# A change to a kernel

A Trainium2 kernel in raw Bass. Each change is traced through the code before it is run; then its result is given, and at the end why.

## The inputs

From the reference program:

~~~python
D_MODEL = 1024
BATCH = 1
SEQ = 256
DEPTH = 1
DEC_BATCH = 8
DEC_SEQ = 8
PAST_LEN = 2048
PAGE_SIZE = 128
M_HEADS = 4
M_V = (2 * D_MODEL) // M_HEADS
M_QK = M_V // 2
M_QK_W = M_HEADS * M_QK
M_V_W = M_HEADS * M_V
S_INNER = 2 * D_MODEL
S_HEADDIM = 64
S_HEADS = S_INNER // S_HEADDIM
S_GROUPS = 4
S_HPG = S_HEADS // S_GROUPS
S_STATE = 128
S_CONV_CH = S_INNER + 2 * S_GROUPS * S_STATE
CONV_W = 4
D_FF = 2816
CHUNK = 128
EPS = 1e-6
N_MOD = 9
SPLITS = (M_QK_W, M_QK_W, M_V_W, M_V_W, M_HEADS, M_HEADS, S_INNER, S_CONV_CH, S_HEADS, D_MODEL, D_MODEL)
IN_W = 2 * M_QK_W + 2 * M_V_W + 2 * M_HEADS + S_INNER + S_CONV_CH + S_HEADS + 2 * D_MODEL
kernel_name = 'hybrid_mlstm_ssd_macaron_adaln_step'
~~~

The reference program's inputs, by name, type and shape:

~~~text
x_prompt: float32 [1, 256, 1024]
x_sample: float32 [8, 8, 1024]
c_prompt: float32 [1, 1024]
c_sample: float32 [8, 1024]
state_mlstm_C: float32 [1, 8, 4, 256, 512]
state_mlstm_n: float32 [1, 8, 4, 256]
state_mlstm_m: float32 [1, 8, 4]
state_mlstm_conv: float32 [1, 8, 3, 2048]
state_ssm: float32 [1, 8, 32, 64, 128]
state_ssm_conv: float32 [1, 8, 3, 3072]
ada_w: float32 [1, 1024, 9216]
ada_b: float32 [1, 9216]
norm_ff1: float32 [1, 1024]
ff1_w1: float32 [1, 1024, 2816]
ff1_w3: float32 [1, 1024, 2816]
ff1_w2: float32 [1, 2816, 1024]
norm_mix: float32 [1, 1024]
w_in: float32 [1, 1024, 13352]
m_conv_w: float32 [1, 4, 2048]
m_conv_b: float32 [1, 2048]
m_if_b: float32 [1, 8]
m_head_g: float32 [1, 2048]
w_pa: float32 [1, 2048, 1024]
s_conv_w: float32 [1, 4, 3072]
s_conv_b: float32 [1, 3072]
s_dt_bias: float32 [1, 32]
s_A_log: float32 [1, 32]
s_D: float32 [1, 32]
s_norm_g: float32 [1, 2048]
w_pb: float32 [1, 2048, 1024]
w_out: float32 [1, 1024, 1024]
norm_ff2: float32 [1, 1024]
ff2_w1: float32 [1, 1024, 2816]
ff2_w3: float32 [1, 1024, 2816]
ff2_w2: float32 [1, 2816, 1024]
final_norm: float32 [1024]
~~~

## The kernel

This version passes the check below. Parts that the changes do not touch are left out, as marked.

~~~python
import concourse.bass as bass
from concourse import mybir
from contextlib import ExitStack
FP32 = mybir.dt.float32
F32R = mybir.dt.float32r
ACT = mybir.ActivationFunctionType
ALU = mybir.AluOpType
AX = mybir.AxisListType
D = 1024
TP, SB, ST = 256, 8, 8
TS = SB * ST
T = TP + TS
KD = D // 128
DFF = 2816
KF = DFF // 128
NSEQ = 1 + SB
NMOD = 9
MH, DV, DK = 4, 512, 256
SH, SG, SN = 32, 4, 128
# ... lines 20 to 26 left out
SLOTS = 4
# ... lines 28 to 33 left out
ADA_HEAD = (4, 5, 6, 7, 0, 1, 2, 3)
FRONT = (("ada", 4), ("ada", 5), ("ada", 6), ("ada", 7), ("up1", 0), ("up1", 1), ("ada", 0), ("ada", 1), ("up1", 2), ("ada", 2), ("ada", 3), ("up1", 3))
FRONT_EARLY = 4
# ... lines 37 to 46 stand in the diff
TILES_BEFORE = (0, 8, 16)
ROW_UNITS = (("v", 0), ("v", 1), ("v", 2), ("v", 3), ("mo", 0), ("mo", 1))
HEAD_UNITS = tuple(tuple([("v", 4 * h + 4 + i) for i in range(4)] + [("mo", 2 * h + 2), ("mo", 2 * h + 3)]) for h in range(MH - 1)) + \
    (tuple(("mo", 8 + i) for i in range(8)),)
PA_ORDER = (0, 2, 4, 6, 1, 3, 5, 7) + tuple(range(8, 16))
PART_ORDER = (0, 2, 4, 1, 3, 5) + tuple(range(6, 16))
STEP_SLOTS = (1, 2, 4, 5)
TURN_SLOTS = ({}, {3: 0, 4: 1, 5: 2}, {0: 3, 3: 4, 4: 5, 5: 6}, {0: 7, 3: 8, 4: 9, 5: 10, 6: 11})
EARLY = {name: [(name, 0), (name, 1)] for name in ("qk", "up2")}
CONV_AT = {0: (), 1: (), 2: (0,), 3: (1,), 4: (2,), 5: (3, 4), 6: (5,), 7: (6, 7)}
XBC_FIRST = tuple(range(16, 24)) + tuple(range(4))
# ... lines 58 to 70 stand in the diff
    return ROWS_BEFORE[norm] + LOW_AT[norm][kc]
class Unit:
    def __init__(self, name, q, tiles, parts, kc, split):
        self.name, self.q, self.kc, self.split = name, q, kc, split
        self.own, self.part = divmod(q, parts)
        self.parts, self.opens, self.closes = parts, self.part == 0, self.part == parts - 1
        self.rows = range(self.part * kc, (self.part + 1) * kc)
class Stream:
    SHAPES = {
        "ada": (NMOD * D // 256, 1, KD, 1, False), "up1": (2 * KF, 1, KD, 2, True), "down1": (KD, 2, KF // 2, 1, True),
        "qk": (16, 1, KD, 2, True), "v": (16, 1, KD, 2, True), "mo": (16, 1, KD, 2, True), "pa": (KD, 2, 8, 2, True),
# ... lines 82 to 86 left out
    def __init__(self, order):
        self.units, self.panels, self.split_units, self.at = [], [], [], {}
        panel_at, bank_at = {}, {}
        bank, uses = 3, [0] * 4
        self.left_by, slot_of, panels_in, kept = {}, {}, [[] for _ in range(SLOTS)], False
        for name, q in order:
            tiles, parts, kc, per_panel, split = self.SHAPES[name]
            u = Unit(name, q, tiles, parts, kc, split)
            u.n, u.done = len(self.units), len(self.units) + 1
            u.j, u.new_panel = q % per_panel, q % per_panel == 0
            if u.new_panel:
                panel_at[name, q // per_panel] = len(self.panels)
                self.panels.append([])
            u.panel = panel_at[name, q // per_panel]
            self.panels[u.panel].append(u)
            if u.new_panel:
                if (name, q) == KEPT_FROM:
                    self.kept_slot = min(range(SLOTS), key=lambda s: panels_in[s][-1])
# ... lines 105 to 112 stand in the diff
                    slot_of[u.panel] = slot, 16 * len(panels_in[slot])
                if (name, q) == KEPT_TO:
                    kept = False
            u.slot, u.arrivals = slot_of[u.panel]
            u.width, u.chunks = (256, kc) if parts == 1 else (128, kc * per_panel)
# ... lines 118 to 126 stand in the diff
                uses[bank] += 1
            u.bank, u.uses = bank_at[name, u.own]
            u.freed = u.uses + 1
            u.uses_after = tuple(uses)
            self.at[name, q] = u
            self.units.append(u)
    def of(self, name):
        return [u for u in self.units if u.name == name]
    def range(self, first, last):
        return self.units[self.at[first].n:self.at[last].n + 1]
# ... lines 137 to 147 left out
def unit_order():
    order = list(FRONT)
    for q in range(FRONT_EARLY, 2 * KF):
        order.append(("up1", q))
        order += [("ada", a) for a in ADA_AFTER_UP.get(q, ())]
    for q in range(2 * KD):
        order.append(("down1", q))
        order += [("ada", a) for a in ADA_AFTER_DOWN.get(q, ())]
    order += [("qk", q) for q in range(16)] + list(ROW_UNITS) + [u for head in HEAD_UNITS for u in head]
    order += [("pa", q) for q in PA_ORDER]
    order += [("xbc", q) for q in XBC_FIRST]
    order += [u for phase in PHASE_UNITS for u in phase_order(phase)] + four_each(TAIL_UNITS)
    order += [("pb", q) for q in PART_ORDER]
    order += [("out", q) for q in range(KD)]
    for q in range(2 * KF):
# ... lines 163 to 168 stand in the diff
        self.eng, self.sem, self.n = eng, sem, 0
    def link(self, ins):
# ... lines 171 to 177 left out
def build(nc, io, out):
    st = Stream(unit_order())
    units = st.units
    ctx = ExitStack()
    with ctx:
        def sb(name, shape, dtype=FP32):
            return ctx.enter_context(nc.sbuf_tensor(name, shape, dtype))
        def sem(name):
            return ctx.enter_context(nc.semaphore(name))
# ... lines 187 to 203 left out
        par = sb("par", [128, 336])
        mod = sb("mod", [128, NMOD * KD, NSEQ])
# ... lines 206 to 225 left out
        c_t = sb("c_t", [128, 96])
# ... lines 227 to 265 left out
        def part(off, *shape):
            n = 1
            for s in shape:
                n *= s
            used[0] = max(used[0], off + n)
            assert off + n <= ARENA, off + n
            v = arena[:, off:off + n]
            if len(shape) == 2:
                v = v.rearrange("p (a b) -> p a b", b=shape[1])
            if len(shape) == 3:
                v = v.rearrange("p (a b c) -> p a b c", b=shape[1], c=shape[2])
            return v
# ... lines 278 to 285 left out
        cum_rows = rounded("cum_rows", 14592, 448)
        gate_hi = rounded("gate_hi", 19712, KD * 40)[:, :].rearrange("p (k g) -> p k g", g=40)
# ... lines 288 to 299 stand in the diff
        xg_s = [part(0, KD, TS), part(19200, KD, TS), part(10240, KD, TS)]
        bias_row = part(23552, 256)
        mod_row = [part(23040 + 256 * r, 256) for r in range(2)]
        y_rows = part(0, 3, D)
# ... lines 304 to 346 left out
        banks = [ctx.enter_context(nc.psum_tensor(f"bank{b}", [128, 512], FP32)) for b in range(4)]
        aux4 = ctx.enter_context(nc.psum_tensor("aux4", [128, 4, 512], FP32))
        aux = [aux4[:, b, :] for b in range(4)]
        slot_in = [sem(f"slot_in{s}") for s in range(SLOTS)]
        unit_done = sem("unit_done")
        bank_free = [sem(f"bank_free{b}") for b in range(4)]
        names = """c_in x_in packs_in late_in idents_made front_turned front_read old_sent4 old_sent5 x_turned x_read
            hist_turned hist_read mod_turned mod_read hi_done lo_done sq_ready sumsq_done root_ready inverse_ready u_hi_ready u_lo_ready res_done
# ... lines 355 to 360 left out
            ph_mm ph_copied hmask_ready ht_mm ht_read up_mm up_done yi_mm yi_read yi_tr yi_add gsq_ready gss_done
            grs_ready rr_ready rr_mm gnorm_high gate_open gnorm_done sq_summed xr_ready us_ready yw_ready y_turned y_first y_done y_done_v rowsum_done y_out small_made rows_rooted pad_zero merged act_chain dve_chain pool_chain shift_mm early_put early_made gain_made""".split()
# ... lines 363 to 369 stand in the diff
        tail_sent = [sem(f"tail_sent{h}") for h in range(2)]
        prompt_sent = sem("prompt_sent")
# ... lines 372 to 447 left out
        def four(ap):
            return ap.rearrange("p (t n) -> p t n", n=SN)
        def place(u):
            return u.own if u.name == "qk" else 16 + (u.own + 8) % 24
        def phase_units(gr):
            return [st.at[name, q] for name, q in phase_order(PHASE_UNITS[gr])]
        def tail_units():
# ... lines 455 to 464 stand in the diff
            return w[:, :, u.j * 128:(u.j + 1) * 128] if u.parts == 1 else w[:, u.j * u.kc:(u.j + 1) * u.kc, :]
        def bank_of(u):
            return banks[u.bank][:, 0:T]
# ... lines 468 to 471 left out
        def _(sp_):
            sp_.dma_start(c_rows[0:1, :], io["c_prompt"]).then_inc(S["c_in"], 16)
            sp_.dma_start(c_rows[1:9, :], io["c_sample"]).then_inc(S["c_in"], 16)
            sp_.dma_start(x_rows[:, 0:2, :], io["x_prompt"][0].rearrange("(c p) d -> p c d", p=128)).then_inc(S["x_in"], 16)
            sp_.dma_start(x_rows[0:64, 2, :], io["x_sample"].rearrange("b t d -> (b t) d")).then_inc(S["x_in"], 16)
            def late_parameters():
# ... lines 478 to 489 left out
                with nc.allow_non_contiguous_dma(reason="a few parameter columns"):
                    for dst, src in rows:
                        sp_.dma_start(dst, src).then_inc(S["late_in"], 16)
            def late_packs():
# ... lines 494 to 504 left out
                with nc.allow_non_contiguous_dma(reason="a few parameter columns"):
                    for dst, src in rows:
                        sp_.dma_start(dst, src).then_inc(S["packs_in"], 16)
            def load(u):
                left = st.slot_left_by(u)
                if left is not None and left.split:
                    sp_.wait_ge(S["lo_done"], left.split_no + 1)
                elif left is not None:
                    sp_.wait_ge(unit_done, left.done)
                if left is not None and (left.name, left.q) in (("qk", 1), ("up2", 1)):
                    sp_.wait_ge(S["shift_mm"], shift_at(1 if left.name == "qk" else 2, 1))
                if left is not None and (left.name, left.q) in (("up1", 1), ("up1", 3)):
# ... lines 517 to 522 stand in the diff
                    sp_.wait_ge(S["kt_mm"], 8)
                    sp_.wait_ge(S["qk_mm"], MH)
                    sp_.wait_ge(S["q_ready"], 1)
                for k in (2 * j, 2 * j + 1):
                    n = step_of(h, k)
                    use, r = divmod(n, C_BUFFERS)
                    if use:
                        sp_.wait_ge(old_out[r], old_out_base[r] + 16 * use)
                    elif r == 4:
                        sp_.wait_ge(S["lo_done"], st.kept_left[-1].split_no + 1)
                    sp_.dma_start(cbuf(r), c_of(io["state_mlstm_C"], SAMPLE_ORDER[k], h)).then_inc(old_in[r], 16)
            steps = [(st.at[HEAD_UNITS[h][i]].n, h, j) for h in range(MH) for j, i in enumerate(STEP_SLOTS)]
            def state_loads(n):
                gr, j = divmod(n, 4)
                r = n % 4
                sp_.wait_ge(state_out[r], 16 * old_uses[r] + 32 * gr)
                for s in range(2):
# ... lines 540 to 548 stand in the diff
                    state_loads(n)
                while steps and steps[0][0] + 3 <= u.n:
                    memory_loads(*steps.pop(0)[1:])
                if (u.name, u.q) == ("pa", 4):
                    for r in range(4, C_BUFFERS):
                        sp_.wait_ge(old_out[r], old_out_base[r] + 16 * old_uses[r])
                load(u)
                if (u.name, u.q) == ("qk", 10):
                    sp_.wait_ge(S["xr_ready"], TILES_BEFORE[1] + KD)
                    sp_.wait_ge(S["early_made"], early_at(1, 3))
# ... lines 559 to 564 stand in the diff
            for signal, count, c, half in (("y_done_v", 1, 0, 0), ("y_done", 1, 0, 1), ("y_done_v", 2, 1, 1),
                                           ("y_done", 2, 2, 1), ("y_done_v", 3, 2, 0), ("y_done", 3, 1, 0)):
                sp_.wait_ge(S[signal], count)
                cols = slice(half * 512, (half + 1) * 512)
                if c < 2:
                    sp_.dma_start(out["y_p"][0, c * 128:(c + 1) * 128, cols], y_rows[:, c, cols]).then_inc(S["y_out"], 16)
                else:
                    sp_.dma_start(out["y_s"].rearrange("b t d -> (b t) d")[:, cols], y_rows[0:64, 2, cols]).then_inc(S["y_out"], 16)
            sp_.wait_ge(S["y_out"], 6 * 16)
        @block.gpsimd
        def _(pool):
# ... lines 576 to 612 left out
            def first_samples():
                for pair in range(4):
                    k = slice(2 * pair, 2 * pair + 2)
                    pool.wait_ge(S["gain_made"], pair + 1)
                    nc.gpsimd.tensor_tensor(xg_s[0][:, k, :].rearrange("p k (b t) -> p k b t", t=ST), x_t[:, k, TP:T].rearrange("p k (b t) -> p k b t", t=ST),
                                            gain[:, k, 1:NSEQ].unsqueeze(3).to_broadcast([128, 2, SB, ST]), ALU.mult).then_inc(S["us_ready"], 1)
            def first_shifted():
# ... lines 620 to 623 left out
                for pair in range(4):
                    k = slice(2 * pair, 2 * pair + 2)
                    us = u_t[:, k, TP:T].rearrange("p k (b t) -> p k b t", t=ST)
                    pool.wait_ge(S["mod_read"], panels_read(pair) + 1)
                    nc.gpsimd.tensor_tensor(us, us, mod[:, k, 1:NSEQ].unsqueeze(3).to_broadcast([128, 2, SB, ST]), ALU.add).then_inc(S["us_ready"], 1)
            def gained_samples(n):
                for kc in range(KD):
                    pool.wait_ge(S["res_done"], before_gap(n, kc))
                    nc.gpsimd.tensor_tensor(sequences(xg_s[n][:, kc, :]), sequences(x_t[:, kc, TP:T]),
                                            gain[:, kc, 1:NSEQ].unsqueeze(2).to_broadcast([128, SB, ST]), ALU.mult).then_inc(S["us_ready"], 1)
# ... lines 634 to 640 left out
            def normed_samples(n, shift):
                pool.wait_ge(S["inverse_ready"], inverse_at(n, 0))
                pool.wait_ge(S["u_lo_ready"], gained_at(n, KD - 1))
                ch.link(nc.gpsimd.tensor_tensor(xg_s[n][:, :, :], xg_s[n][:, :, :], rs[:, None, TP:T].to_broadcast([128, KD, TS]), ALU.mult))
                nc.gpsimd.tensor_tensor(u_t[:, :, TP:T].rearrange("p k (b t) -> p k b t", t=ST), xg_s[n][:, :, :].rearrange("p k (b t) -> p k b t", t=ST),
                                        mod[:, shift * KD:(shift + 1) * KD, 1:NSEQ].unsqueeze(3).to_broadcast([128, KD, SB, ST]), ALU.add).then_inc(S["us_ready"], 1)
# ... lines 647 to 784 left out
        def _(pe):
            def turn(dst, src, rows):
                return nc.tensor.transpose(dst, src, ident[0:rows, 0:rows])
            def mm(dst, lhs, rhs, first=True, last=True):
                return nc.tensor.matmul(dst, lhs, rhs, start=first, stop=last)
            def early_high(u, first, end):
                if first == 0 and u.uses:
                    pe.wait_ge(bank_free[u.bank], u.uses)
# ... lines 793 to 796 left out
            def early_low(u, first, end, closes=False):
                for kc in range(first, end):
                    pe.wait_ge(S["u_lo_ready"], gained_at(0, kc))
                    ins = mm(bank_of(u), w_hi[u.split_no % 2][:, kc, :], first_lo[:, kc, :], False, closes and kc == KD - 1)
                if closes:
                    ins.then_inc(unit_done, 1)
            def early_rest(u, first, end, closes=False):
# ... lines 804 to 806 left out
                if closes:
                    ins.then_inc(unit_done, 1)
            def front_shift():
                pe.wait_ge(S["mod_read"], panels_read(len(ADA_HEAD)))
# ... lines 811 to 820 left out
            def dense(u, high=u_hi, low=u_lo, late=None, inner=None, behind=1):
                bank, r = bank_of(u), u.split_no % 2
                if u.opens and u.uses:
                    pe.wait_ge(bank_free[u.bank], u.uses)
                pe.wait_ge(S["hi_done"], u.split_no + 1)
                if late is not None:
# ... lines 827 to 836 left out
                    mm(bank, w_lo[r][:, KD - 1, :], high[:, KD - 1, :], False, True).then_inc(unit_done, 1)
# ... lines 838 to 849 left out
                ins.then_inc(unit_done, 1)
            def ada(u):
                w = panel_dst(u)
                pe.wait_ge(home(u), u.arrivals)
                if u.uses:
                    pe.wait_ge(bank_free[u.bank], u.uses)
                for kc in range(KD):
                    g = kc % 4
                    ins = mm(banks[u.bank][32 * g:32 * g + 32, 0:256], c_t[:, NSEQ * kc:NSEQ * kc + 32], w[:, kc, :], kc < 4, kc >= 4)
                ins.then_inc(unit_done, 1)
            def ada_pair(first, second):
                for u in (first, second):
                    pe.wait_ge(home(u), u.arrivals)
                if second.uses:
                    pe.wait_ge(bank_free[second.bank], second.uses)
                for kc in range(KD):
                    for g in range(4):
                        u = (first, second)[g // 2]
                        ins = mm(banks[u.bank][32 * g:32 * g + 32, 0:128], c_t[:, NSEQ * kc:NSEQ * kc + 32],
# ... lines 869 to 874 stand in the diff
                if n == 2:
                    pe.wait_ge(S["early_made"], early_at(1, 1))
                w, columns = panel_dst(u), mod[:, :, :].rearrange("p q s -> p (q s)")
                for kc in range(KD):
                    g, first = kc % 4, NSEQ * (shift * KD + kc)
# ... lines 880 to 886 left out
            def dense_early(u, n):
                bank, r, high, low = bank_of(u), u.split_no % 2, gained_hi[n], gained_lo[n]
                if u.uses:
                    pe.wait_ge(bank_free[u.bank], u.uses)
# ... lines 891 to 894 left out
                for kc in range(KD - 1):
                    pe.wait_ge(S["u_lo_ready"], gained_at(n, kc))
# ... lines 897 to 907 left out
                pe.wait_ge(S["u_lo_ready"], gained_at(n, kc))
                mm(bank, w_hi[r][:, kc, :], low[:, kc, :], False, True).then_inc(unit_done, 1)
            def normed_units(us, n, inner=None):
                for i, u in enumerate(us):
                    if u.uses:
                        pe.wait_ge(bank_free[u.bank], u.uses)
# ... lines 914 to 923 left out
                for i, u in enumerate(us):
                    for kc in range(KD):
                        pe.wait_ge(S["u_lo_ready"], low_at(n, kc))
                        ins = mm(bank_of(u), w_hi[u.split_no % 2][:, kc, :], u_lo[:, kc, :], False, i == 0 and kc == KD - 1)
                    if i == 0:
                        ins.then_inc(unit_done, 1)
# ... lines 930 to 933 left out
                ins.then_inc(unit_done, 1)
# ... lines 935 to 938 left out
            def mod_columns(u):
                p = ada_place(u.q)
                r = p % 2
# ... lines 942 to 948 stand in the diff
                pe.wait_ge(S["sq_summed"], n + 1 if n < 2 else n + SG + 1)
                mm(aux[0][:, 0:T], ones[:, :], sq[:, 0, :], True, False)
# ... lines 951 to 953 left out
            def turn_x(kc):
                b = aux[kc % 2]
                if kc == 0:
                    pe.wait_ge(S["x_in"], 32)
                elif kc >= 2:
# ... lines 959 to 1006 left out
            def late_transposes(q):
# ... lines 1008 to 1012 left out
                if q == 16:
                    pe.wait_ge(S["hist_read"], 1)
                    for m in range(5):
                        ins = turn(aux[1][:, 96 * m:96 * m + 96], sh_rows[0:96, m * 128:(m + 1) * 128], 96)
                    ins.then_inc(S["hist_turned"], 1)
                if q == 19:
                    pe.wait_ge(S["hist_read"], 2)
                    turn(aux[1][:, 0:96], sh_rows[0:96, 5 * 128:6 * 128], 96)
                    turn(aux[1][:, 96:160], n_rows[0:64, :], 64).then_inc(S["hist_turned"], 1)
                if q == 22:
                    pe.wait_ge(S["hist_read"], 4)
                    pe.wait_ge(S["packs_in"], 11 * 16)
                    turn(aux[1][:, 0:104], pk[0:104, 0, :], 104)
                    turn(aux[1][:, 104:216], pk[0:112, 1, :], 112)
# ... lines 1027 to 1037 stand in the diff
                    pending = panel(u, pending)
                else:
                    if u.q == FRONT_EARLY:
                        normed_units((u, st.at["up1", u.q + 1]), 0, inner=front_shift_columns)
                    elif u.q > FRONT_EARLY + 1:
                        dense(u)
                    late_transposes(u.q)
            for u in st.range(("down1", 0), ("down1", 2 * KD - 1)):
                if u.name == "ada":
                    pending = panel(u, pending)
                else:
                    if u.q == 2 * KD - 1:
                        for v in pending:
                            mod_columns(v)
                        pending = []
# ... lines 1053 to 1075 left out
            for u in st.of("qk"):
# ... lines 1077 to 1085 left out
                if u.q == 4:
                    pe.wait_ge(S["gate_lin"], 1)
                    pe.wait_ge(S["mod_read"], panels_read(ADA_LAST_DOWN + 1))
# ... lines 1089 to 1095 left out
            def turn_v(u):
                r = u.own % 2
                pe.wait_ge(bank_free[u.bank], u.freed)
                if u.own < 4:
                    x = banks[3]
                    if u.own == 0:
                        pe.wait_ge(bank_free[3], st.at["qk", 15].uses_after[3])
# ... lines 1103 to 1438 left out
            def group_roots(gr):
# ... lines 1440 to 1443 left out
                if gr == 2:
                    pe.wait_ge(S["yi_add"], SG)
# ... lines 1446 to 1477 left out
            for u in st.range(("up2", 4), ("up2", 2 * KF - 1)):
                if u.name == "ada":
                    pending = panel(u, pending)
# ... lines 1481 to 1498 left out
            pe.wait_ge(S["sq_summed"], 4 + SG)
# ... lines 1500 to 1508 left out
        def _(act):
# ... lines 1510 to 1513 left out
            def high_ahead(u, last=units[-1]):
                done = sum(1 for v in units[:u.n + 1] if v.split)
                while highs[0] < min(done + AHEAD, len(st.split_units)):
# ... lines 1517 to 1519 left out
                    act.wait_ge(slot_in[v.slot], v.arrivals)
                    if v.split_no >= 2:
                        act.wait_ge(unit_done, st.split_units[v.split_no - 2].done)
                    nc.scalar.activation(w_hi[v.split_no % 2][:, 0:v.kc, :], panel_part(v), ACT.Copy).then_inc(S["hi_done"], 1)
# ... lines 1524 to 1532 stand in the diff
                    return
                act.wait_ge(unit_done, u.done)
                if p >= 2:
                    act.wait_ge(S["mod_turned"], p - 1)
                copy(mod_row[p % 2][:, :], banks[u.bank][:, 0:256]).then_inc(bank_free[u.bank], 1)
# ... lines 1538 to 1543 left out
            def root(n):
                act.wait_ge(S["sumsq_done"], n + 1)
                nc.scalar.activation(rs[:, :], aux[0][:, 0:T], ACT.Sqrt, bias=eps_col[:, 0:1], scale=1.0 / D).then_inc(S["root_ready"], 1)
            def tile_high(n, shift, kc):
                act.wait_ge(S["xr_ready"], TILES_BEFORE[n] + kc + 1)
                nc.scalar.activation(u_hi[:, kc, 0:TP], u_t[:, kc, 0:TP], ACT.Identity, bias=mod[:, shift * KD + kc, 0:1]).then_inc(S["u_hi_ready"], 1)
# ... lines 1550 to 1556 left out
            def first_norm_high(pair):
                act.wait_ge(S["mod_read"], panels_read(pair) + 1)
# ... lines 1559 to 1579 left out
            def gap(n, shift, name):
                us = [st.at[name, q] for q in range(4)]
# ... lines 1582 to 1599 left out
            act.wait_ge(S["c_in"], 32)
            nc.scalar.activation(c_rows[0:9, :], c_rows[0:9, :], ACT.Silu).then_inc(S["front_read"], 1)
            act.wait_ge(S["front_turned"], 1)
            copy(c_t[:, 0:72], aux[1][:, 0:72]).then_inc(S["front_read"], 1)
            act.wait_ge(S["front_turned"], 2)
            copy(par[:, 0:80], aux[2][:, 256:336]).then_inc(S["front_read"], 1)
# ... lines 1606 to 1954 left out
            for gr in range(SG):
                us = phase_units(gr)
# ... lines 1957 to 2006 left out
            for i, u in enumerate(tail_units()):
# ... lines 2008 to 2020 left out
                if i == 4:
                    squares(3)
                    nc.scalar.activation(merged_g[:, 0:4, :], merged_g[:, 0:4, :], ACT.Sigmoid).then_inc(S["gate_open"], 1)
                    for r in range(4):
                        act.wait_ge(state_out[r], 16 * old_uses[r] + 32 * SG)
                    act.wait_ge(prompt_sent, 16 * (MH + SG))
# ... lines 2027 to 2051 left out
            def result(kc):
                if kc >= 2:
                    act.wait_ge(S["y_turned"], kc - 1)
                nc.scalar.activation(xw[:, kc % 2, :], x_t[:, kc, :], ACT.Copy, scale=par[:, 96 + kc:97 + kc]).then_inc(S["yw_ready"], 1)
# ... lines 2056 to 2066 left out
            nc.scalar.activation(rs_t[0:64, 2:3], aux[3][0:64, 2:3], ACT.Sqrt, bias=eps_col[0:64, 0:1], scale=1.0 / D).then_inc(S["root_ready"], 1)
# ... lines 2068 to 2074 left out
        def _(dve):
# ... lines 2076 to 2078 left out
            V.memset(c_t[:, 72:96], 0.0).then_inc(S["small_made"], 1)
# ... lines 2080 to 2084 left out
            def low_ahead(u, last=units[-1]):
                done = sum(1 for v in units[:u.n + 1] if v.split)
                while lows[0] < min(done + AHEAD, len(st.split_units)):
# ... lines 2088 to 2093 left out
                        .then_inc(S["lo_done"], 1)
                    lows[0] += 1
# ... lines 2096 to 2102 stand in the diff
                m = mod[:, 2 * p:2 * p + 2, :]
                ch.link(V.tensor_reduce(m, aux[2 + r][:, 0:256].rearrange("p (j g s) -> p j s g", j=2, g=4)[:, :, 0:NSEQ, :], AX.X, ALU.add))
                V.tensor_tensor(m, m, par[:, 2 * p:2 * p + 2].unsqueeze(2).to_broadcast([128, 2, NSEQ]), ALU.add).then_inc(S["mod_read"], 1)
            def new_gain(scale, norm_col):
                g = par[:, norm_col:norm_col + KD].unsqueeze(2).to_broadcast([128, KD, NSEQ])
                dve.wait_ge(S["mod_read"], panels_read(4 * scale + 4))
# ... lines 2109 to 2117 left out
            def tiles_low(n, shift, first, end):
                for kc in range(first, end):
                    dve.wait_ge(S["xr_ready"], TILES_BEFORE[n] + kc + 1)
                    dve.wait_ge(S["u_hi_ready"], high_at(n, kc))
                    V.scalar_tensor_tensor(out=u_lo[:, kc, 0:TP], in0=u_t[:, kc, 0:TP], scalar=mod[:, shift * KD + kc, 0:1],
                                           in1=u_hi[:, kc, 0:TP].bitcast(FP32), op0=ALU.add, op1=ALU.subtract).then_inc(S["u_lo_ready"], 1)
            def samples_low(n, first, end):
                k = slice(first, end)
                dve.wait_ge(S["u_hi_ready"], high_at(n, first))
                V.tensor_tensor(u_lo[:, k, TP:T], u_t[:, k, TP:T], u_hi[:, k, TP:T].bitcast(FP32), ALU.subtract).then_inc(S["u_lo_ready"], 1)
# ... lines 2128 to 2131 left out
            def up(u):
# ... lines 2133 to 2137 left out
                dve.wait_ge(bank_free[w1.bank], w1.freed)
                if (w1.name, w1.q) in EARLY["up2"]:
                    dve.wait_ge(S["early_put"], early_at(2, 2 + w1.q))
                dve.wait_ge(unit_done, u.done)
                a = one(ff_a, t % 4)
                V.tensor_tensor(a, bank_of(u).unsqueeze(1), a, ALU.mult).then_inc(bank_free[u.bank], 1)
                dve.wait_ge(bank_free[u.bank], u.freed)
                halves(ff_hi, ff_lo, t, a, "h_split")
            def residual(u, count0):
# ... lines 2147 to 2149 left out
                dve.wait_ge(unit_done, u.done)
                x1, x2 = x_t[:, kc, 0:TP], x_t[:, kc, TP:T]
                ch.inc(V.scalar_tensor_tensor(out=x1, in0=banks[b][:, 0:TP], scalar=half_g[:, kc, 0:1], in1=x1, op0=ALU.mult, op1=ALU.add))
                V.tensor_tensor(sequences(res_tmp[:, r, :]), sequences(banks[b][:, TP:T]),
                                half_g[:, kc, 1:NSEQ].unsqueeze(2).to_broadcast([128, SB, ST]), ALU.mult).then_inc(bank_free[b], 1)
                dve.wait_ge(bank_free[b], u.freed)
                V.tensor_tensor(x2, x2, res_tmp[:, r, :], ALU.add).then_inc(S["res_done"], 1)
                dve.wait_ge(S["res_done"], count0 + kc + 1)
            def gained_low(n, kc):
# ... lines 2159 to 2162 left out
                V.tensor_tensor(lo[:, kc, TP:T], xg_s[n][:, kc, :], hi[:, kc, TP:T].bitcast(FP32), ALU.subtract).then_inc(S["u_lo_ready"], 1)
            def new_half_g(gate_mod, factor):
                dve.wait_ge(S["mod_read"], panels_read(4 * gate_mod + 4))
# ... lines 2166 to 2173 left out
            def first_gain(pair):
                mod_add(st.at["ada", 4 + pair])
                k = slice(2 * pair, 2 * pair + 2)
                dve.wait_ge(S["mod_read"], pair + 1)
                g = par[:, 72 + 2 * pair:74 + 2 * pair].unsqueeze(2).to_broadcast([128, 2, NSEQ])
                V.scalar_tensor_tensor(out=gain[:, k, :], in0=mod_of(1)[:, k, :], scalar=1.0, in1=g, op0=ALU.add, op1=ALU.mult).then_inc(S["gain_made"], 1)
            def first_gained_low(pair):
# ... lines 2181 to 2186 left out
                V.tensor_tensor(first_lo[:, k, TP:T], xg_s[0][:, k, :], first_hi[:, k, TP:T].bitcast(FP32), ALU.subtract).then_inc(S["u_lo_ready"], 1)
# ... lines 2188 to 2190 left out
            def first_scaled(u):
                dve.wait_ge(unit_done, u.done)
                V.tensor_tensor(ff_a[:, u.q, :], bank_of(u), rs[:, :], ALU.mult).then_inc(bank_free[u.bank], 1)
# ... lines 2194 to 2212 left out
            dve.wait_ge(S["mod_read"], panels_read(1) + 1)
# ... lines 2214 to 2219 left out
            dve.wait_ge(S["mod_read"], panels_read(3) + 1)
# ... lines 2221 to 2225 left out
            V.tensor_copy(bias_cols[:, :, :], aux[1][:, 256:384].rearrange("p (g s) -> p g s", g=4)[:, :, 0:NSEQ]).then_inc(S["early_made"], 1)
            dve.wait_ge(S["early_made"], 1)
            for u in early:
                dve.wait_ge(bank_free[u.bank], u.freed)
            samples = ff_a[:, :, TP:T].rearrange("p q (b t) -> p q b t", t=ST)
            V.tensor_tensor(samples, samples, bias_cols[:, :, 1:NSEQ].unsqueeze(3).to_broadcast([128, 4, SB, ST]), ALU.add).then_inc(S["early_made"], 1)
            low_ahead(early[3])
            dve.wait_ge(S["early_put"], 2)
            for t in range(2):
                a, b = ff_a[:, t, :], ff_a[:, 2 + t, :]
                ch.inc(V.scalar_tensor_tensor(out=a[:, 0:TP], in0=b[:, 0:TP], scalar=bias_cols[:, 2 + t, 0:1], in1=a[:, 0:TP], op0=ALU.add, op1=ALU.mult))
                ch.link(V.tensor_tensor(a[:, TP:T], b[:, TP:T], a[:, TP:T], ALU.mult))
# ... lines 2238 to 2248 stand in the diff
                    up(u)
                else:
                    pending = panel(u, pending)
# ... lines 2252 to 2260 left out
            for u in st.range(("down1", 0), ("down1", 2 * KD - 1)):
                if u.name == "ada":
                    low_ahead(u, st.at["qk", 0])
                    pending = panel(u, pending)
                    continue
                if u.q == 2 * KD - 1:
                    for v in pending:
                        mod_add(v)
                    pending = []
# ... lines 2270 to 2273 left out
            def early_scaled(n, u):
                dve.wait_ge(unit_done, u.done)
# ... lines 2276 to 2281 left out
                V.tensor_tensor(samples, sequences(x[:, TP:T]), sequences(rs[:, TP:T]), ALU.mult).then_inc(bank_free[u.bank], 1)
                dve.wait_ge(bank_free[u.bank], u.freed)
                V.tensor_tensor(samples, samples, bias_cols[:, u.q, 1:NSEQ].unsqueeze(2).to_broadcast([128, SB, ST]), ALU.add).then_inc(S["early_made"], 1)
            def gap_norm(n, shift, name):
                us = [st.at[name, q] for q in range(4)]
# ... lines 2287 to 2289 left out
                V.tensor_reduce(bias_cols[:, 0:2, :], aux[1][:, 256:512].rearrange("p (j g s) -> p j s g", j=2, g=4)[:, :, 0:NSEQ, :], AX.X, ALU.add).then_inc(S["early_made"], 1)
# ... lines 2291 to 2304 left out
            def conv(u, padded, depth, accs, b_col, w_col, tiles, inner=None):
                own, c = u.own, place(u)
                r = (c - (0 if u.name == "qk" else 16)) % depth
                dve.wait_ge(bank_free[u.bank], u.freed)
# ... lines 2309 to 2792 left out
            for u in st.range(("up2", 0), ("up2", 2 * KF - 1)):
# ... lines 2794 to 2796 left out
                else:
                    pending = panel(u, pending)
# ... lines 2799 to 2834 left out
~~~

## The check

Each version is built for the chip and then run in the instruction-level simulator with its race detector on. The run must end, and the outputs must be finite and agree with the reference within bounds. A version can fail by a data race, a semaphore race, a deadlock, NaN or inf, wrong values, a read of memory that it has not written, or a refusal by the build. The simulator fills memory that was never written with NaN and refuses most reads of bytes that still belong to an earlier tile.

## Change 1, to the kernel above

~~~diff
--- before.py
+++ after.py
@@ -37,10 +37,12 @@
 FRONT_LOADS = (("ada", 4), ("ada", 5), ("ada", 6), ("up1", 0), ("ada", 7), ("up1", 2), ("ada", 0), ("ada", 1), ("ada", 2), ("ada", 3))
 FRONT_HOME = {4: 0, 5: 1, 6: 2, 7: 3, 2: 0, 3: 1}
 BESIDE_EARLY = FRONT_LOADS[5:] + (("up1", 4), ("up1", 6))
-ADA_AFTER_UP = {q: (8 + 2 * i, 9 + 2 * i) for i, q in enumerate((9, 13, 17, 21, 25, 29, 33, 37, 41))}
-ADA_AFTER_DOWN = {3: (26, 27), 7: (28, 29), 11: (30, 31)}
-ADA_AFTER_UP2 = {9: (32, 33), 21: (34, 35)}
+ADA_AFTER_UP = {q: tuple(range(8 + 4 * i, 12 + 4 * i)) for i, q in enumerate((9, 16, 23, 30, 36, 42))}
+ADA_AFTER_DOWN = {}
+ADA_AFTER_UP2 = {15: (32, 33, 34, 35)}
 ADA_LAST_DOWN = 31
+ADA_GROUPS = ((4,), (5,), (6,), (7,), (0, 1), (2, 3)) + tuple(ADA_AFTER_UP.values()) + tuple(ADA_AFTER_DOWN.values()) + tuple(ADA_AFTER_UP2.values())
+FOURS = tuple(g for g in ADA_GROUPS if len(g) == 4)
 HIGH_AT = ((3, 3, 6, 6, 9, 9, 12, 12), (3, 3, 4, 5, 6, 7, 8, 9), (3, 3, 4, 5, 6, 7, 8, 9))
 LOW_AT = ((2, 3, 5, 6, 8, 9, 11, 12), tuple(range(2, 10)), tuple(range(2, 10)))
 ROWS_BEFORE = (4, 24, 41)
@@ -58,13 +60,15 @@
 PHASE_UNITS = ((("xbc", 4), ("ga", 0)), (("xbc", 8), ("z", 0)), (("xbc", 12), ("z", 4)), (("gb", 0), ("z", 8)))
 TAIL_UNITS = (("z", 12), ("ga", 4), ("gb", 4))
 def ada_place(p):
-    if 4 <= p < len(ADA_HEAD):
-        return p - 4
-    return 4 + p // 2 if p < 4 else 2 + p // 2
+    return next(i for i, group in enumerate(ADA_GROUPS) if p in group)
 def panels_read(end):
-    return ada_place(end)
-def second_of_pair(name, q):
-    return name == "ada" and q % 2 == 1 and not 4 <= q < len(ADA_HEAD)
+    return ada_place(end) if end < NMOD * D // 256 else len(ADA_GROUPS)
+def group_of(q):
+    return ADA_GROUPS[ada_place(q)]
+def place_of(q):
+    if q in FRONT_HOME:
+        return FRONT_HOME[q]
+    return q % 4 if len(group_of(q)) == 4 and q % 4 < 2 else None
 def high_at(norm, kc):
     return ROWS_BEFORE[norm] + HIGH_AT[norm][kc]
 def low_at(norm, kc):
@@ -105,8 +109,9 @@
                     self.kept_left, kept = self.panels[panels_in[self.kept_slot][-1]], True
                 held = [slot_of[panel_at["up1", p]][0] for p in range(2) if (name, q) in BESIDE_EARLY and panel_at.get(("up1", p)) in slot_of]
                 slot = min((s for s in range(SLOTS) if not (kept and s == self.kept_slot) and s not in held), key=lambda s: panels_in[s][-1] if panels_in[s] else s - SLOTS)
-                if name == "ada" and q in FRONT_HOME:
-                    self.left_by[u.panel], slot_of[u.panel] = None, (None, 16 if q >= 4 else 32)
+                if name == "ada" and place_of(q) is not None:
+                    self.left_by[u.panel] = None
+                    slot_of[u.panel] = None, 16 * sum(1 for a in range(NMOD * D // 256) if place_of(a) == place_of(q) and ada_place(a) <= ada_place(q))
                 else:
                     self.left_by[u.panel] = panels_in[slot][-1] if panels_in[slot] else None
                     panels_in[slot].append(u.panel)
@@ -118,9 +123,11 @@
             if split:
                 u.split_no = len(self.split_units)
                 self.split_units.append(u)
-            if second_of_pair(name, q):
+            if name == "ada" and q != group_of(q)[0]:
                 u.opens = False
                 bank_at[name, u.own] = bank_at[name, u.own - 1]
+            if (name, q) == ("qk", 0):
+                bank = 1
             if u.opens:
                 bank = (bank + 1) % (2 if name in self.TWO_BANKS or (name, u.own) in self.TWO_OPEN else 4)
                 bank_at[name, u.own] = bank, uses[bank]
@@ -163,6 +170,15 @@
         order.append(("up2", q))
         order += [("ada", a) for a in ADA_AFTER_UP2.get(q, ())]
     order += [("down2", q) for q in range(2 * KD)]
+    return order
+def load_order(units):
+    order = [u for u in units if u.new_panel]
+    for four in FOURS:
+        first, second = (next(u for u in order if (u.name, u.q) == ("ada", a)) for a in four[0:2])
+        at = order.index(first)
+        del order[at:at + 2]
+        order.insert(at - 2, first)
+        order.insert(at, second)
     return order
 class Chain:
     def __init__(self, eng, sem):
@@ -288,12 +304,12 @@
         gate_lo = rounded("gate_lo", 20032, KD * 40)[:, :].rearrange("p (k g) -> p k g", g=40)
         sb("arena_kept", [128, ARENA])
         mh_rows = part(0, 512)
-        sh_rows = part(2048, 768)
+        sh_rows = part(20480, 768)
         front_panel = [part(off, 2048) for off in (512, 2560, 12160, 14208)]
         pk = part(4608, 3, 128)
         x_rows = part(5504, 3, D)
         c_rows = part(8576, D)
-        n_rows = part(512, 128)
+        n_rows = part(21248, 128)
         ff_a = part(19200, 4, T)
         sq = part(20480, KD, T)
         u_t = part(20480, KD, T)
@@ -363,7 +379,8 @@
         S = {n: sem(n) for n in names}
         state_in = [sem(f"state_in{h}") for h in range(MH)]
         state_out = [sem(f"state_out{h}") for h in range(MH)]
-        old_in, old_in_base = state_in + [S["c_in"], S["x_in"]], (32, 32, 16, 16, 32, 32)
+        front_uses = [sum(1 for a in range(ADA_LAST_DOWN + 1) if place_of(a) == r) for r in range(4)]
+        old_in, old_in_base = state_in + [S["c_in"], S["x_in"]], tuple(16 * n for n in front_uses) + (32, 32)
         old_out, old_out_base = state_out + [S["old_sent4"], S["old_sent5"]], (0,) * C_BUFFERS
         old_uses = [len(range(r, MH * SB, C_BUFFERS)) for r in range(C_BUFFERS)]
         small_out = sem("small_out")
@@ -455,10 +472,15 @@
             return [st.at[name, q] for name, q in four_each(TAIL_UNITS)]
         gate_no = {u.n: i for i, u in enumerate(u for u in units if u.name in ("ga", "z"))}
         def home(u):
-            return state_in[FRONT_HOME[u.q]] if u.slot is None else slot_in[u.slot]
+            return state_in[place_of(u.q)] if u.slot is None else slot_in[u.slot]
+        def arrived(u):
+            if u.slot is None and u.q > ADA_LAST_DOWN:
+                r = place_of(u.q)
+                return u.arrivals + 16 * old_uses[r] + 32 * SG
+            return u.arrivals
         def panel_dst(u):
             if u.slot is None:
-                return front_panel[FRONT_HOME[u.q]].rearrange("p (k n) -> p k n", n=u.width)
+                return front_panel[place_of(u.q)].rearrange("p (k n) -> p k n", n=u.width)
             return ring[u.slot][:, 0:u.chunks * u.width].rearrange("p (k n) -> p k n", n=u.width)
         def panel_part(u):
             w = panel_dst(u)
@@ -517,6 +539,10 @@
                     sp_.wait_ge(S["shift_mm"], 1)
                 if u.name == "ada" and u.q in (2, 3):
                     sp_.wait_ge(unit_done, st.at["ada", u.q + 2].done)
+                elif u.slot is None and u.q > ADA_LAST_DOWN:
+                    sp_.wait_ge(unit_done, st.at["out", KD - 1].done)
+                elif u.slot is None and u.q >= len(ADA_HEAD):
+                    sp_.wait_ge(unit_done, st.at["ada", u.q - 6 if u.q < len(ADA_HEAD) + 2 else u.q - 4].done)
                 sp_.dma_start(panel_dst(u), panel_source(u)).then_inc(home(u), 16)
             def memory_loads(h, j):
                 if h == 0 and j == 0:
@@ -540,9 +566,7 @@
                     sp_.dma_start(four(state_of(n, s)), h_of(io["state_ssm"], j + 4 * s, gr)).then_inc(state_in[r], 16)
             states_before = {("xbc", 2): (0, 1, 2, 3), ("z", 2): (4, 5), ("z", 4): (6,), ("xbc", 12): (7,), ("z", 6): (8, 9),
                              ("gb", 0): (10,), ("gb", 2): (11,), ("z", 10): (12, 13), ("z", 12): (14,), ("z", 14): (15,)}
-            for u in [st.at[name, q] for name, q in FRONT_LOADS] + units[len(FRONT):]:
-                if not u.new_panel:
-                    continue
+            for u in [st.at[name, q] for name, q in FRONT_LOADS] + load_order(units[len(FRONT):]):
                 if (u.name, u.q) == ("xbc", 2):
                     sp_.wait_ge(unit_done, st.at["pa", 2 * KD - 1].done)
                 for n in states_before.get((u.name, u.q), ()):
@@ -559,6 +583,7 @@
                     for h in range(MH):
                         sp_.dma_start(key_rows[32 * h:32 * h + 8, :], io["state_mlstm_n"][0, :, h, :]).then_inc(S["late_in"], 16)
                 if (u.name, u.q) == ("up1", 8):
+                    sp_.wait_ge(S["u_lo_ready"], low_at(0, KD - 1))
                     late_parameters()
                 if (u.name, u.q) == ("up1", 12):
                     late_packs()
@@ -869,6 +894,16 @@
                                  panel_dst(u)[:, kc, g % 2 * 128:(g % 2 + 1) * 128], kc == 0, kc == KD - 1)
                         if kc == KD - 1 and g % 2:
                             ins.then_inc(unit_done, 1)
+            def ada_four(us):
+                for u in us:
+                    pe.wait_ge(home(u), arrived(u))
+                if u.uses:
+                    pe.wait_ge(bank_free[u.bank], u.uses)
+                for kc in range(KD):
+                    for g, u in enumerate(us):
+                        ins = mm(banks[u.bank][32 * g:32 * g + 32, 0:256], c_t[:, NSEQ * kc:NSEQ * kc + 32], panel_dst(u)[:, kc, :], kc == 0, kc == KD - 1)
+                        if kc == KD - 1:
+                            ins.then_inc(unit_done, 1)
             def shift_rows(n, shift, u):
                 pe.wait_ge(slot_in[u.slot], u.arrivals)
                 pe.wait_ge(S["mod_read"], panels_read(4 * shift + 8))
@@ -942,7 +977,7 @@
                 pe.wait_ge(bank_free[u.bank], u.freed)
                 if p >= 2:
                     pe.wait_ge(S["mod_read"], p - 1)
-                for j in range(1 if second_of_pair(u.name, u.q) else 2):
+                for j in range(1 if len(group_of(u.q)) == 2 else 2):
                     ins = turn(aux[2 + r][:, j * 128:(j + 1) * 128], mod_row[r][:, j * 128:(j + 1) * 128], 128)
                 ins.then_inc(S["mod_turned"], 1)
             def sum_squares_most(n):
@@ -1027,11 +1062,17 @@
                     turn(aux[1][:, 216:336], pk[0:120, 2, :], 120).then_inc(S["hist_turned"], 1)
             pending = []
             def panel(u, pending):
-                if u.q % 2 == 0:
+                group = group_of(u.q)
+                if u.q == group[0]:
                     for v in pending:
                         mod_columns(v)
                     return []
-                ada_pair(st.at["ada", u.q - 1], u)
+                if u.q < group[-1]:
+                    return pending
+                if len(group) == 2:
+                    ada_pair(st.at["ada", group[0]], u)
+                else:
+                    ada_four([st.at["ada", q] for q in group])
                 return [u]
             for u in st.range(("up1", FRONT_EARLY), ("up1", 2 * KF - 1)):
                 if u.name == "ada":
@@ -1524,9 +1565,9 @@
                     highs[0] += 1
             def ada_row(u):
                 p = ada_place(u.q)
-                if not 4 <= u.q < len(ADA_HEAD):
-                    if not second_of_pair(u.name, u.q):
-                        return
+                if u.q < group_of(u.q)[-1]:
+                    return
+                if len(group_of(u.q)) == 2:
                     act.wait_ge(unit_done, u.done)
                     act.wait_ge(S["mod_turned"], p - 1)
                     copy(mod_row[p % 2][:, 0:128], banks[u.bank][:, 0:128]).then_inc(bank_free[u.bank], 1)
@@ -2096,7 +2137,13 @@
             def mod_add(u):
                 p, r = u.q, ada_place(u.q) % 2
                 dve.wait_ge(S["mod_turned"], ada_place(p) + 1)
-                if second_of_pair(u.name, p):
+                if len(group_of(p)) == 4:
+                    V.tensor_tensor(mod[:, 2 * p - 6:2 * p + 2, :].rearrange("p (g j) s -> p j g s", j=2),
+                                    aux[2 + r][:, 0:256].rearrange("p (j g s) -> p j g s", j=2, g=4)[:, :, :, 0:NSEQ],
+                                    par[:, 2 * p - 6:2 * p + 2].rearrange("p (g j) -> p j g", j=2).unsqueeze(3).to_broadcast([128, 2, 4, NSEQ]), ALU.add)\
+                        .then_inc(S["mod_read"], 1)
+                    return
+                if len(group_of(p)) == 2:
                     V.tensor_tensor(mod[:, 2 * p - 2:2 * p + 2, :], aux[2 + r][:, 0:128].rearrange("p (g s) -> p g s", g=4)[:, :, 0:NSEQ],
                                     par[:, 2 * p - 2:2 * p + 2].unsqueeze(2).to_broadcast([128, 4, NSEQ]), ALU.add).then_inc(S["mod_read"], 1)
                     return
@@ -2238,11 +2285,11 @@
                 halves(ff_hi, ff_lo, t, one(ff_a, t), "h_split")
             pending = []
             def panel(u, pending):
-                if u.q % 2 == 0:
+                if u.q == group_of(u.q)[0]:
                     for v in pending:
                         mod_add(v)
                     return []
-                return [u]
+                return [u] if u.q == group_of(u.q)[-1] else pending
             for u in st.range(("up1", FRONT_EARLY), ("up1", 2 * KF - 1)):
                 low_ahead(u)
                 if u.name != "ada":
~~~

### Trace

1. Hunks in order.
- Constants: panels 8 to 35 are regrouped in fours.
- Helpers: `ada_place` becomes a group index, and `place_of` names a front panel.
- Stream: arrivals, bank sharing within a group, and `bank = 1` before qk 0.
- `load_order` reorders the loads.
- `sh_rows` moves to 20480 and `n_rows` to 21248.
- `old_in_base` is computed, and `arrived` is new.
- `load` gets two waits, and `late_parameters` gets one.
- PE `ada_four`, `mod_columns` and `panel`; ACT `ada_row`; DVE `mod_add` and `panel`.

2. Groups. `ADA_AFTER_UP` gives 9: 8-11, 16: 12-15, 23: 16-19, 30: 20-23, 36: 24-27, 42: 28-31. up2 15 takes 32-35, and NMOD*D//256 = 36. `ADA_GROUPS` has 13 entries: singles 0-3, (0,1)=4, (2,3)=5, 8-11=6, up to 28-31=11 and 32-35=12. `panels_read` gives 4,4,5,5 for pairs 0..3, 6 for 8, 7 for 12, 9 for 20, 12 for 32 and 13 for 36. Each group adds one to `mod_read`, so a value g means groups 0..g-1 are finished. The counts agree.

3. `ada_four` writes rows 32g to 32g+31 of one bank, 256 columns, `start` at kc 0 and `stop` at kc 7 for each g. Could one start clear another's bits? The Trainium skill's PSUM page limits the cleared region to the bank and the quadrants written, and each g owns one quadrant. Stationary columns reach 9*7+32 = 95 of the 96 in `c_t`. Each unit increments `unit_done` once, in g order. The four units are adjacent in `units`, so the counts match `done`.

4. Layout through the transpose. `mod_row` is 256 wide, and `mod_columns` turns j = 0 and 1 because the group length is 4. aux[j*128+32g+s] therefore holds column block j of panel g, which is mod index 2*(p-3+g)+j with p the last panel. `mod_add` writes `mod[:, 2*p-6:2*p+2]` viewed (g j) as j g s, with the parameter viewed the same way. For p=11 that is 16..23, which is right. The shape is [128,2,4,9] on all three operands, with one PSUM input, which is legal on VectorE.

5. Pending flush. up1's last group runs after up1 42, inside the range ending at up1 43, so `[ada 31]` remains pending. PE flushes it at down1 15 with `mod_columns(v)`, and DVE with `mod_add(v)`. PE waits `mod_read` 10, and DVE has by then added group 10 on meeting ada 28. ACT waits `mod_turned` 10, which PE reaches when it meets ada 28. There is no cycle. The up2 flush point for 35 is in left-out lines.

6. Banks. Later units of a group share the bank of q-1, and only the first opens. From bank 3, the front's ten opens end at bank 1. The old path adds 40+9 opens, then 8+3, reaching 61, so bank 1 before qk 0, provided up1 and down1 rotate over four banks. The new path would reach 55, bank 3, and `bank = 1` restores the old start. `uses` still counts per bank, so the next user's wait is right. `turn_v` takes its count from `uses_after`.

7. Arrivals. Place 0 holds 4, 2, 8, 12, 16, 20, 24, 28, 32, giving 16, 32, 48 ... 128, 144. `front_uses` is 8, 8, 1, 1, so the bases are 128, 128, 16, 16. For 32, `arrived` adds 16*6 memory loads and 32*4 state loads (two DMAs per n, four n per r). That equals the printed increments on `state_in[0]`. Place 1 is the same. The state waits themselves are left out.

8. Load order. For 8-11 the list is up1 4, up1 6, up1 8, ada 8... Deleting two, then inserting at at-2 and at, gives up1 4, ada 8, up1 6, ada 9, up1 8, ada 10, ada 11. Ring panels keep their mutual order, so slots and `slot_in` counts hold. ada 8 waits for ada 2, ada 9 for ada 3, ada 12 for ada 8 and ada 28 for ada 24: each the previous reader of that place. When SP waits for ada 8, everything through up1 12 and ada 11 has been loaded, so PE can get there. No deadlock is found.

9. Do the front panels, 512..4608, meet other tensors? `mh_rows` ends at 512, `pk` starts at 4608, and `xg_s[0]` ends at 512. `sh_rows` (2048..2816) and `n_rows` (512..640) have left. A buffer written there for the next norm would follow down1 results, and PE reads ada 28 and 29 before any down1 matmul. The Trainium skill's TensorE page says matmuls complete in program order.

10. `sh_rows`, 20480..21248, and `n_rows`, to 21376, now overlap `u_t` and `sq` (20480..23040). `ff_a` ends exactly at 20480. Can the late DMA overwrite `u_t` while it is read? SP now waits `u_lo_ready` at `low_at(0, 7)` = 4+12 = 16, the last low part; `tiles_low` and `samples_low` wait for `u_hi_ready` first, so ACT's reads are behind it. The later `sq` write needs down1 residuals, after PE's transposes at up1 16 and 19. Both ends are ordered.

11. Does that wait stop SP too early? It comes with up1 8. By then all head panels, up1 4 and 6, and ada 8 and 9 have been issued. The first norm needs panels 0-3 and 4-7 and `par[:, 0:80]`, copied at the front. Nothing printed there needs `late_in`.

12. ada 32 and 33 go to 512..4608 before up2 12 and 14, after `out` 7 is done. `y_rows` (0..3072) is written only at the end. ACT has waited for `state_out` and `prompt_sent` in the tail. `xg_s[2]` lies at 10240, clear. The offsets of `gained_hi[2]` and `gained_lo[2]` are left out. This overlap remains the unproved one.

13. Weighing: counts, layouts, banks and load waits all close. The riskiest printed access is the late DMA into `u_t`'s bytes, closed by `sp_.wait_ge(S["u_lo_ready"], low_at(0, KD - 1))`. The remaining doubt is the late front-panel load in up2 and the unseen flush. The forecast is a pass.

Verdict before the run: it passes the check (chance of passing: 80 in 100).

### Result

The version passed the check. It also gave the right result on a Trainium2 chip.

## Why change 1 passed

A near version deadlocked:

~~~text
DeadlockException: Deadlock detected!
simulate(): machine quiescent with 48 timeline(s) still parked — deadlock:
  core 0 I-11448: parked on SemWait { wait: SyncWait { sync_type: semaphore, id: 100, ant_name: Some("slot_in0"), wait_mode: sem_ge_imm, wait_value: Some(160), wait_reg: None }, receive_overhead_ns: 4 }
  core 0 I-13900: parked on SemWait { wait: SyncWait { sync_type: semaphore, id: 124, ant_name: Some("hi_done"), wait_mode: sem_ge_imm, wait_value: Some(47), wait_reg: None }, receive_overhead_ns: 7 }
[cut]
~~~

From that version to this one:

~~~diff
--- before.py
+++ after.py
@@ -38,5 +38,5 @@
 FRONT_HOME = {4: 0, 5: 1, 6: 2, 7: 3, 2: 0, 3: 1}
 BESIDE_EARLY = FRONT_LOADS[5:] + (("up1", 4), ("up1", 6))
-ADA_AFTER_UP = {q: tuple(range(8 + 4 * i, 12 + 4 * i)) for i, q in enumerate((9, 16, 23, 30, 37, 43))}
+ADA_AFTER_UP = {q: tuple(range(8 + 4 * i, 12 + 4 * i)) for i, q in enumerate((9, 16, 23, 30, 36, 42))}
 ADA_AFTER_DOWN = {}
 ADA_AFTER_UP2 = {15: (32, 33, 34, 35)}
@@ -127,4 +127,6 @@
                 u.opens = False
                 bank_at[name, u.own] = bank_at[name, u.own - 1]
+            if (name, q) == ("qk", 0):
+                bank = 1
             if u.opens:
                 bank = (bank + 1) % (2 if name in self.TWO_BANKS or (name, u.own) in self.TWO_OPEN else 4)
~~~

The place most easily broken is the last group of `ADA_AFTER_UP`. The loops run over `st.range(("up1", FRONT_EARLY), ("up1", 2 * KF - 1))` and `st.range(("down1", 0), ("down1", 2 * KD - 1))`. Units ordered after up1 43 and before down1 0 lie in neither. With 42 as last key, ada 28 to 31 precede up1 43 and are executed.

The near version used 43. By the printed loops, nothing multiplies ada 28 to 31, yet they are in `units` and every later `u.done` counts them. After up1 (44), ada 0 to 27 (28) and down1 0 and 1, `unit_done` is 74. ada 30 has `done` 75. By the printed choice of slots, with none kept yet, the four panels before down1 0 in the ring are up1 40, up1 42, ada 30 and ada 31, so down1 2 takes the slot of ada 30 and waits in `load` at `sp_.wait_ge(unit_done, left.done)` for 75.

The message fits: `hi_done` 47 is `split_no` 46, which is down1 2 after 44 up1 units and two down1 units. `slot_in0` 160 is a slot's tenth panel: 36 ring panels precede down1 0, nine in each slot, and down1 2 is the tenth in slot 0. The message does not name the units; the counts do. The other added line, `bank = 1`, changes banks only from qk 0 on, so it cannot release down1 2.

The rule comes from the code: each unit counted in `done` must be executed.

The trace in hindsight. The forecast was right. Step 5 decided it: "inside the range ending at up1 43" is the fact the near version broke, though the last step ranked another access as riskiest.

One false detail, also in step 5: "`mod_turned` 10, which PE reaches when it meets ada 28". Group 9 is ada 20 to 23 and is turned when PE meets ada 24, giving 10; at ada 28 the count becomes 11. The conclusion stands.

Step 6 was conditional on four-bank rotation, with `TWO_BANKS` left out. Steps 5 and 12 left the up2 flush and the `gained_hi[2]` and `gained_lo[2]` offsets open. The simulator pass shows neither failing there, and the chip run gave the right result.

To carry over. When units are inserted into an order that loops consume by ranges, check that the last insertion still lies between a range's two ends, since a unit counted in `done` but never run leaves later waits on `unit_done` short.
